# A change to a kernel

A Trainium2 kernel in raw Bass. Each change is traced through the code before it is run; then its result is given, and at the end why.

## The inputs

From the reference program:

~~~python
D_MODEL = 1024
BATCH = 1
SEQ = 256
DEPTH = 2
GRID_W = 64
CTX_LEN = 256
HEAD_DIM = 64
A_Q_HEADS = 8
A_KV_HEADS = 2
B_HEADS = 4
B_KEY_DIM = 128
B_VAL_DIM = 128
HGRN_CHUNK = 32
C_HEADS = 16
NA_ROWS = 8
NA_COLS = 16
D_FF = 2816
CONV_W = 3
ROPE_THETA = 10000.0
Q_BLOCK = 128
EPS = 1e-6
ATTN_SCALE = HEAD_DIM ** -0.5
HGRN_SCALE = B_KEY_DIM ** -0.5
N_EVEN = (DEPTH + 1) // 2
N_ODD = DEPTH // 2
A_Q_W = A_Q_HEADS * HEAD_DIM
A_KV_W = A_KV_HEADS * HEAD_DIM
B_K_W = B_HEADS * B_KEY_DIM
B_V_W = B_HEADS * B_VAL_DIM
EVEN_IN_W = A_Q_W + 2 * A_KV_W + 3 * B_K_W + 2 * B_V_W
EVEN_SPLITS = (A_Q_W, A_Q_W + A_KV_W, A_Q_W + 2 * A_KV_W, A_Q_W + 2 * A_KV_W + B_K_W,
               A_Q_W + 2 * A_KV_W + 2 * B_K_W, A_Q_W + 2 * A_KV_W + 3 * B_K_W,
               A_Q_W + 2 * A_KV_W + 3 * B_K_W + B_V_W)
EVEN_OUT_W = A_Q_W + B_V_W
C_W = C_HEADS * HEAD_DIM
CHUNK = 64
N_BRANCH = 3
POOL_GROUPS = 4
POOL_GW = 128
POOL_W = POOL_GROUPS * POOL_GW
ML_HEADS = 4
ML_DH = 128
def setup_inputs(seed=0):
    out = dict(first_inputs(seed))
    for name, value in second_inputs(seed + 1).items():
        if name != "x":
            out[name + "_2"] = value
    return out
def setup_inputs(seed=0):
    import zlib
    import numpy as np
    out = dict(_drawn_inputs(seed))
    spreads = {}
    factors = {'even_q_norm': 3.875,
     'even_k_norm': 3.469,
     'odd_rpb': 4.942,
     'ml_b_i_2': 64.0,
     'moe_b_router_2': 6.178,
     'ml_norm_g_2': 3.133}
    for name, (base, spread) in spreads.items():
        noise = np.random.default_rng([zlib.crc32(name.encode()), seed]).standard_normal(out[name].shape)
        drawn = base * np.exp(spread * noise) if base else spread * noise
        out[name] = __import__('jax').numpy.asarray(drawn.astype(out[name].dtype))
    for name, factor in factors.items():
        out[name] = (out[name] * factor).astype(out[name].dtype)
    return out
~~~

## The kernel

This version passes the check below. Parts that the changes do not touch are left out, as marked.

~~~python
import numpy as np
import concourse.bass as bass
from concourse import mybir
from contextlib import ExitStack
P = 128
D, T, TC = 1024, 256, 512
KT = D // P
DEPTH = 2
A_HEADS, A_KV, DH = 8, 2, 64
B_HEADS, DK = 4, 128
C_HEADS = 16
GRID_W, NA_ROWS, NA_COLS = 64, 8, 16
D_FF, FT = 2816, 2816 // P
POOL_WINDOWS = (2, 4, 8, 16)
ML_HEADS, FOX_HEADS = 4, 8
# ... lines 16 to 18 left out
NEG = -1e30
CAP = 96
# ... lines 21 to 23 left out
MOD_A = 8
# ... lines 25 to 33 left out
def columns(parts):
    at, out = 0, {}
    for name, width in parts:
        out[name] = at
        at += width
# ... lines 39 to 45 stand in the diff
                 + [(f"n{i}_{l}", KT) for l in range(DEPTH) for i in range(4)]
                 + [("q_norm", 1), ("k_norm", 1), ("out_norm", 1)]
# ... lines 48 to 54 left out
def build(nc, dram, out):
    f32, u8, u32 = mybir.dt.float32, mybir.dt.uint8, mybir.dt.uint32
    ALU, ACT, AX = mybir.AluOpType, mybir.ActivationFunctionType, mybir.AxisListType
# ... lines 58 to 60 left out
    for name, n, _ in STAGES:
# ... lines 62 to 66 left out
    with ctx:
# ... lines 68 to 70 left out
        def S(name):
            if name not in sems:
                sems[name] = ctx.enter_context(nc.semaphore(name))
            return sems[name]
        ring = sb("ring", [P, NSLOT, SLOT])
        X = sb("X", [P, KT, TC])
        H = sb("H", [P, KT, TC])
        Y = sb("Y", [P, KT, TC])
        MIX = sb("MIX", [P, KT, TC])
        PROJ = sb("PROJ", [P, 12288])
        VT = sb("VT", [P, 2560])
        SC = sb("SC", [P, 2048])
        PR = sb("PR", [P, 2, TC])
        PTB = sb("PTB", [P, 2, TC])
# ... lines 85 to 88 left out
        MOD = sb("MOD", [P, DEPTH, 48, 2])
        AB = sb("AB", [P, 4, KT, 2])
        fst = sb("fst", [P, FIRST["_end"]])
        cs = MIX[:, 6, 0:32 * KT].rearrange("p (k c) -> p k c", c=32)
        stat = sb("stat", [P, 16])
        DEC = sb("DEC", [P, 16])
        ST = sb("ST", [P, B_HEADS, P])
        rows = sb("rows", [16, 6, T])
        qw = sb("qw", [P, 1])
        acol = sb("acol", [P, 2, ML_HEADS])
# ... lines 99 to 104 left out
        B = [ctx.enter_context(nc.psum_tensor(f"bank{i}", [P, 512], f32)) for i in range(8)]
        def C(name, width):
            return cst[:, CONSTS[name]:CONSTS[name] + width]
        def W(name, width):
            return par[:, PARAMS[name]:PARAMS[name] + width]
        ident, mean_d, mean_dk, mean_dh = C("ident", P), C("mean_d", P), C("mean_dk", P), C("mean_dh", P)
        ones = C("ones", P)
        eps = C("eps", 1)
        nsel = C("nsel", 12)
# ... lines 114 to 117 left out
        lin_free = S("lin_free")
        class Chain:
            def __init__(self, eng, name):
                self.eng, self.sem, self.n, self.off = eng, S(name), 0, 0
            def __call__(self, ins):
                self.n += 1
                ins.then_inc(self.sem, 1)
# ... lines 125 to 131 left out
        for name, _, _ in STAGES:
            tile_base[name] = tb
# ... lines 134 to 140 stand in the diff
        Q1 = PROJ[:, 0:2048].rearrange("p (k t) -> p k t", t=T)
        V1 = PROJ[:, 6144:10240].rearrange("p (k n) -> p k n", n=D)
        AV = VT[:, 0:512].rearrange("p (k n) -> p k n", n=P)
        BI = VT[:, 512:2560].rearrange("p (k n) -> p k n", n=512)
        P2 = PROJ[:, 0:24 * T].rearrange("p (k t) -> p k t", t=T)
# ... lines 146 to 176 stand in the diff
        def mod_u(n):
# ... lines 178 to 187 stand in the diff
            return MIX[:, 4 + h, T:TC]
# ... lines 189 to 210 left out
        SELW = Y[:, 5, 0:2 * CAP].rearrange("p (j n) -> p j n", n=CAP)
        SELT = Y[0:CAP, 6, 0:T]
        MW = flat(Y[:, 0:3, :]).rearrange("p (h t) -> p h t", h=ML_HEADS)
        MP = flat(Y[:, 3:6, :]).rearrange("p (h t) -> p h t", h=ML_HEADS)
        MH = flat(Y[:, 6:8, :]).rearrange("p (h t) -> p h t", h=ML_HEADS)
# ... lines 216 to 264 left out
        def _(pe):
# ... lines 266 to 281 left out
            def mod_turn(n):
                pe.wait_ge(S("mod_row"), n + 1)
                for t in range(2):
                    mm = pe.matmul(B[5][:, 4 * n + 2 * t:4 * n + 2 * t + 2], MROW[:, n % 2, t * P:(t + 1) * P],
                                   fst[:, FIRST["sel"]:FIRST["sel"] + 2], start=True, stop=True)
                mm.then_inc(S("mod_t"), 1)
            def mod_step(n):
                mod_unit(n)
                if n > MOD_A:
                    mod_turn(n - 1)
# ... lines 292 to 338 left out
            def down(name, width, late):
                h = hid(width)
                with pe.Fori(0, 16 // NSLOT) as it:
                    for j in range(NSLOT // 2):
                        if j == 0:
                            pe.wait_ge(S(late[0]), late[1] - late[2] * (FT - FT // 2))
                        down_tile(base[name] + 2 * j, tile_base[name] + j, j % 2, h, width, FT // 2, it, late=late)
            def gate_tile(l, i):
                w = ring[:, slot_of(base[f"gates{l}"] + i // 2), :].rearrange("p (k n) -> p k n", n=2 * P)
                if i % 2 == 0:
# ... lines 349 to 409 stand in the diff
                    if i >= 2:
                        pe.wait_ge(S("gqa_rt"), i - 1)
                    pe.matmul(B[4 + 2 * (i % 2)][:, 0:TC], mean_dh, MIX[:, i, :], start=True, stop=True).then_inc(S("gqa_ms"), 1)
# ... lines 413 to 469 left out
            def pool(l):
                wg = W(f"w_grp{l}", 4 * P).rearrange("p (g n) -> p g n", n=P)
                pe.wait_ge(S("pool_d"), 4 * l + 4)
                for g in range(4):
                    mm = pe.matmul(B[4 + g // 2][:, (g % 2) * T:(g % 2 + 1) * T], wg[:, g, :], P2[:, g, :], start=True, stop=True)
# ... lines 475 to 499 stand in the diff
                    w = unit(u)[:, 0:12 * P].rearrange("p (b k n) -> p b k n", b=3, n=P)
                    for b, src in enumerate((mix_pool, mix_ml, mix_fox)):
# ... lines 502 to 608 left out
            u0, t0 = base["proj0"], tile_base["proj0"]
# ... lines 610 to 614 left out
                tm_unit(u0 + 11 + j, t0 + 22 + 4 * j, 4)
# ... lines 616 to 622 stand in the diff
            pe.wait_ge(S("hg_mix"), 4)
            wout("wout0", MIX, TC)
# ... lines 625 to 633 left out
            for j in range(4):
                fm_unit(u0 + 4 + j, t0 + 8 + 2 * j, H, TC)
            for j in range(4):
# ... lines 637 to 643 stand in the diff
            pairs("up1", T, ("norm6_out", 0, 1))
            down("down1", T, ("ffn_hid", 2 * FT + 2, 1))
            norm(7, T)
            for l in range(DEPTH):
                norm(8 + 2 * l, T)
                u0, t0 = base[f"tproj{l}"], tile_base[f"tproj{l}"]
# ... lines 650 to 662 stand in the diff
                branch(l)
                wout(f"twout{l}", H[:, :, T:TC], T, ("merged", 8 * l, 1))
# ... lines 665 to 673 left out
        def _(act):
# ... lines 675 to 701 left out
            def conv_ffn(l, width):
# ... lines 703 to 705 left out
                def pair(j, it):
                    act.wait_ge(unit_done, it * NSLOT + (u0 + j + 1))
                    act.wait_ge(S("ffn_hid"), it * NSLOT + (l * FT + j + 1))
                    for t in range(2):
                        col = lambda w: cw[:, bass.ds(it * (4 * NSLOT) + 4 * (t * FT + j) + w, 1)]
                        mm = act.activation(CONV[:, j % 2, t, 0:width], B[(t0 + 2 * j + t) % 4][:, 0:width], ACT.Identity,
                                            bias=col(3), scale=col(1))
# ... lines 713 to 722 left out
            def mod_row(n):
                act.wait_ge(unit_done, mod_u(n) + 1)
                if n >= 2:
                    act.wait_ge(S("mod_t"), n - 1)
                act.activation(MROW[:, n % 2, :], mod_bank(n), ACT.Copy).then_inc(S("mod_row"), 1)
            def gate_tile(l, g):
                if g % 2 == 0:
# ... lines 730 to 736 stand in the diff
                def exps(u):
                    nk = len(ATT[u][5]) * P
# ... lines 739 to 764 stand in the diff
                    act.activation(MIX[:, i, :], proj0(i), ACT.Square).then_inc(S("gqa_sq"), 1)
                if i >= 1:
# ... lines 767 to 769 left out
                    act.activation(GRT[(i - 1) % 2], B[4 + 2 * ((i - 1) % 2)][:, 0:TC], ACT.Sqrt, bias=eps).then_inc(S("gqa_rt"), 1)
# ... lines 771 to 780 left out
            def hgrn_early(i):
                if i == 0:
                    act.wait_ge(lin_free, tile_base["proj0"] + 34 + 4)
                    hgrn_keys(0)
                elif i in (2, 4, 6):
                    soft_part(0, i // 2 - 1)
# ... lines 787 to 805 left out
            def hgrn_norm():
                act.wait_ge(S("hg_done"), 2)
                for h in range(B_HEADS):
                    act.activation(H[:, h, :], B[4 + h][:, :], ACT.Square).then_inc(S("hg_sq"), 1)
                for h in range(B_HEADS):
                    act.wait_ge(S("hg_ms"), h + 1)
                    act.activation(SCv[:, h, :], B[h][:, :], ACT.Sqrt, bias=eps).then_inc(S("hg_rt"), 1)
            def gate_rows(l):
# ... lines 814 to 816 left out
                step(act.activation(rows[0:12, 1, :], rows[0:12, 1, :], ACT.Exp, scale=-1.0))
                act.activation(rows[0:12, 1, :], rows[0:12, 1, :], ACT.Ln, bias=1.0).then_inc(S("ml_ln"), 1)
# ... lines 819 to 833 stand in the diff
                et = 0 if e is None else e * (2 * ET + KT)
# ... lines 835 to 977 left out
        def _(dve):
# ... lines 979 to 1008 left out
            def mod_factors(l, i0, i1):
# ... lines 1010 to 1012 left out
                for i in range(i0, i1):
                    row, pre = FACTORS[i]
                    w = W(f"n{i}_{l}", KT).unsqueeze(2).to_broadcast([P, KT, 2])
                    if pre:
                        ins = dve.scalar_tensor_tensor(out=AB[:, i, :, :], in0=MOD[:, l, row:row + KT, :], scalar=1.0, in1=w,
                                                       op0=ALU.add, op1=ALU.mult)
                    else:
                        ins = dve.tensor_tensor(AB[:, i, :, :], MOD[:, l, row:row + KT, :], w, ALU.mult)
                    step(ins)
            def attention(l):
# ... lines 1023 to 1051 stand in the diff
                for i in range(7):
                    if i < 6:
# ... lines 1054 to 1056 left out
                        dve.scalar_tensor_tensor(out=proj0(i), in0=proj0(i), scalar=qw[:, 0:1] if i < 4 else W("k_norm", 1),
                                                 in1=r, op0=ALU.mult, op1=ALU.mult).then_inc(S("gqa_n"), 1)
# ... lines 1059 to 1061 left out
                        step(dve.tensor_tensor(tmp, B[5 + 2 * ((i - 1) % 2)][:, 0:T], C("sin", T), ALU.mult))
                        step(dve.tensor_tensor(lat, lat, C("cos", T), ALU.mult))
# ... lines 1064 to 1070 left out
            def sums(d, h):
                o, g = (HB[:, h, :], HZ[d][:, h, :]) if d == 0 else (HB[:, h, ::-1], HZ[d][:, h, ::-1])
                ins = dve.tensor_tensor_scan(o, C("reset", TC), g, 0.0, ALU.mult, ALU.add)
                if h == B_HEADS - 1:
                    step(ins)
            def hgrn_early(i):
                if i == 3:
                    dve.wait_ge(lin_free, tile_base["proj0"] + 10 + 4)
                    dve.tensor_scalar(HQ, HQ, float(DK) ** -0.5, None, ALU.mult).then_inc(S("hg_q"), 1)
                elif i == 12:
                    log_forget(0)
                elif 14 <= i < 14 + B_HEADS:
                    sums(0, i - 14)
# ... lines 1084 to 1105 left out
                def products(i):
                    m = LEVELS[i]
                    dve.wait_ge(S("hg_e"), d * (nl - 1) + i)
                    xq, xk = split(HX[i % 3], m)
                    dve.tensor_tensor(xq, xq, split(HQ, m)[0], ALU.mult)
                    dve.tensor_tensor(xk, xk, split(HK, m)[1], ALU.mult).then_inc(S("hg_x"), 1)
# ... lines 1112 to 1180 left out
            def causal_conv(l):
                w = W(f"ml_conv{l}", 32)
                for i in range(8):
                    dve.wait_ge(S("ml_c"), 8 * l + i + 1)
                    u = B[(tile_base[f"tproj{l}"] + 4 + i) % 4]
                    for s in range(1, 4):
                        o = P2[:, 4 + i, s:T]
                        ins = dve.scalar_tensor_tensor(out=o, in0=u[:, 0:T - s], scalar=w[:, 4 * i + 3 - s:4 * i + 4 - s], in1=o,
# ... lines 1189 to 1191 left out
                    ins.then_inc(S("ml_cv"), 1)
            def gate_rows(l):
# ... lines 1194 to 1197 left out
                step(dve.tensor_tensor_scan(bsum, C("ones_row", T)[0:12], z, 0.0, ALU.mult, ALU.add))
# ... lines 1199 to 1235 stand in the diff
                    dve.wait_ge(unit_done, base[f"branch{l}"] + j + 1)
                    dst = (H[:, j, T:TC], PSC[:, 2 * (j % 2), :], PSC[:, 2 * (j % 2) + 1, :])
                    for b in range(3):
                        if j == 0:
                            dve.wait_ge(S("gates_on"), 3 * l + b + 1)
                        dve.tensor_tensor(dst[b], B[(t0 + 3 * j + b) % 4][:, 0:T], G2[:, 8 * b + j, :], ALU.mult).then_inc(lin_free, 1)
                    dve.wait_ge(lin_free, t0 + 3 * j + 3 + 4)
                    step(dve.tensor_tensor(dst[0], dst[0], dst[1], ALU.add))
                    dve.tensor_tensor(dst[0], dst[0], dst[2], ALU.add).then_inc(S("merged"), 1)
            def add_out(name, t0, k, bank, wait):
                dve.wait_ge(unit_done, wait)
                dve.tensor_tensor(X[:, k, 0:T], X[:, k, 0:T], B[bank][:, 0:T], ALU.add).then_inc(lin_free, 1)
# ... lines 1248 to 1326 left out
            for l in range(DEPTH):
# ... lines 1328 to 1333 stand in the diff
                name = f"twout{l}"
# ... lines 1335 to 1379 left out
        def _(pool):
# ... lines 1381 to 1397 left out
            def window_means(l):
                pool.wait_ge(lin_free, tile_base[f"tproj{l}"] + 4 + 4)
                for g, w in enumerate(POOL_WINDOWS):
                    src, s, n = P2[:, g, :], 1, 0
                    while s < w:
# ... lines 1403 to 1405 left out
                        src, s, n = dst, 2 * s, n + 1
                    step(pool.tensor_tensor(PSC[:, 2, :], src, C("rcount", 4 * T)[:, g * T:(g + 1) * T], ALU.mult))
                    step(pool.tensor_tensor(P2[:, g, :], PSC[:, 2, :], P2[:, g, :], ALU.subtract))
# ... lines 1409 to 1422 stand in the diff
            for l in range(DEPTH):
                window_means(l)
    return nc
def constants():
    c = np.zeros((P, CONSTS["_end"]), np.float32)
    def put(name, a):
        c[0:a.shape[0], CONSTS[name]:CONSTS[name] + a.shape[1]] = a
# ... lines 1430 to 1443 left out
    ang = np.concatenate([(t // GRID_W)[None, :].astype(np.float32) * freq[:, None],
                          (t % GRID_W)[None, :].astype(np.float32) * freq[:, None]]).astype(np.float32)
# ... lines 1446 to 1452 stand in the diff
    put("ones_row", np.ones((P, T)))
# ... lines 1454 to 1465 left out
def layout(x):
# ... lines 1467 to 1485 left out
    out["proj0"] = tiles(np.concatenate([aq, *kk, bq, bf, bb, bg, bi, av, av], axis=1))
    out["proj1"] = tiles(f["odd_w_qkv"][0])
    out["wout0"], out["wout1"] = tiles(f["even_w_out"][0]), tiles(f["odd_w_out"][0])
    mods = np.concatenate([tiles(f["w_mod"][l]) for l in range(DEPTH)])
# ... lines 1490 to 1509 left out
    def put(name, a):
        p[0:a.shape[0], PARAMS[name]:PARAMS[name] + a.shape[1]] = a
# ... lines 1512 to 1534 left out
    put("q_norm", np.tile(f["even_q_norm"][0], 2)[:, None])
    put("k_norm", np.tile(f["even_k_norm"][0], 2)[:, None])
# ... lines 1537 to 1546 left out
    dx = c[None, :] - c[:, None] + NA_COLS - 1
# ... lines 1548 to 1554 stand in the diff
    from concourse.bass_utils import run_bass_kernel_spmd
    arrays = layout(inputs)
    nc = bacc.Bacc("TRN2", target_bir_lowering=False, num_devices=1)
    dram = {n: nc.dram_tensor("in_" + n, a.shape, mybir.dt.from_np(a.dtype), kind="ExternalInput").ap() for n, a in arrays.items()}
# ... lines 1559 to 1563 left out
~~~

## The check

Each version is built for the chip and then run in the instruction-level simulator with its race detector on. The run must end, and the outputs must be finite and agree with the reference within bounds. A version can fail by a data race, a semaphore race, a deadlock, NaN or inf, wrong values, a read of memory that it has not written, or a refusal by the build. The simulator fills memory that was never written with NaN and refuses most reads of bytes that still belong to an earlier tile.

## Change 1, to the kernel above

~~~diff
--- before.py
+++ after.py
@@ -39,7 +39,7 @@
     out["_end"] = at
     return out
 CONSTS = columns([("ident", P), ("mean_d", P), ("mean_dk", P), ("mean_dh", P), ("ones", P), ("swap", P),
-                  ("cos", T), ("sin", T), ("reset", TC), ("causal_add", P), ("causal_mul", P), ("nsel", 12),
+                  ("cos", T), ("sin", T), ("reset", TC), ("causal_add", 2 * P), ("causal_mul", P), ("nsel", 12),
                   ("rcount", 4 * T), ("ones_row", T), ("iota", CAP), ("eps", 1)])
 FIRST = columns([("c", KT * 2), ("sel", 2)])
 PARAMS = columns([(f"b_mod{l}", 48) for l in range(DEPTH)]
@@ -134,7 +134,9 @@
             tb += ntiles[name]
         def slot_of(u):
             return u % NSLOT
-        BIAS = PROJ[:, 22 * TC:24 * TC].rearrange("p (h n) -> p h n", h=2)
+        BIAS = PROJ[:, 20 * TC:24 * TC].rearrange("p (s n) -> p s n", n=TC)
+        def bias_slot(v):
+            return BIAS[:, (v + 2) % 4, :]
         def proj0(i):
             return PROJ[:, i * TC:(i + 1) * TC]
         K1 = PROJ[:, 2048:6144].rearrange("p (k t) -> p k t", t=TC)
@@ -146,31 +148,43 @@
         G2 = PROJ[:, 24 * T:48 * T].rearrange("p (k t) -> p k t", t=T)
         V2 = VT[:, 0:2048].rearrange("p (k n) -> p k n", n=D)
         BR = rows[0:12, 3, :]
-        ATT = []
-        for h in range(A_HEADS):
-            lo = DH * (h % 2)
-            g = h // (A_HEADS // A_KV)
+        ATT, ATT_OUT = [], []
+        for hp in range(A_HEADS // 2):
+            g = 2 * hp // (A_HEADS // A_KV)
             for qt in range(4):
-                q = proj0(h // 2)[lo:lo + DH, qt * P:(qt + 1) * P]
                 kt = range(4) if qt < 2 else range(2, 4)
-                k = proj0(4 + g)[lo:lo + DH, kt[0] * P:(kt[-1] + 1) * P]
-                ATT.append((0, h, qt, q, k, [AV[:, j, g * DH:(g + 1) * DH] for j in kt],
-                            MIX[lo:lo + DH, h // 2, qt * P:(qt + 1) * P]))
-        for h in range(C_HEADS):
-            lo = DH * (h % 2)
-            for qt in range(2):
-                ATT.append((1, h, qt, Q1[lo:lo + DH, h // 2, qt * P:(qt + 1) * P], K1[lo:lo + DH, h // 2, :],
-                            [V1[:, j, h * DH:(h + 1) * DH] for j in range(4)],
-                            MIX[lo:lo + DH, h // 2, qt * P:(qt + 1) * P]))
+                for lo in (0, DH):
+                    q = proj0(hp)[lo:lo + DH, qt * P:(qt + 1) * P]
+                    k = proj0(4 + g)[lo:lo + DH, kt[0] * P:(kt[-1] + 1) * P]
+                    ATT.append((0, 2 * hp + lo // DH, qt, q, k, [AV[:, j, g * DH:(g + 1) * DH] for j in kt]))
+                ATT_OUT.append(MIX[:, hp, qt * P:(qt + 1) * P])
+        for qt in range(2):
+            for hp in range(C_HEADS // 2):
+                for lo in (0, DH):
+                    h = 2 * hp + lo // DH
+                    ATT.append((1, h, qt, Q1[lo:lo + DH, hp, qt * P:(qt + 1) * P], K1[lo:lo + DH, hp, :],
+                                [V1[:, j, h * DH:(h + 1) * DH] for j in range(4)]))
+                ATT_OUT.append(MIX[:, hp, qt * P:(qt + 1) * P])
         for l in range(DEPTH):
-            for h in range(FOX_HEADS):
-                lo = DH * (h % 2)
+            for hp in range(FOX_HEADS // 2):
                 for qt in range(2):
-                    ATT.append((2 + l, h, qt, P2[lo:lo + DH, 16 + h // 2, qt * P:(qt + 1) * P],
-                                P2[lo:lo + DH, 20 + h // 2, 0:(qt + 1) * P],
-                                [V2[:, j, 512 + h * DH:512 + (h + 1) * DH] for j in range(qt + 1)],
-                                MIX[lo:lo + DH, 4 + h // 2, T + qt * P:T + (qt + 1) * P]))
+                    for lo in (0, DH):
+                        h = 2 * hp + lo // DH
+                        ATT.append((2 + l, h, qt, P2[lo:lo + DH, 16 + hp, qt * P:(qt + 1) * P],
+                                    P2[lo:lo + DH, 20 + hp, 0:(qt + 1) * P],
+                                    [V2[:, j, 512 + h * DH:512 + (h + 1) * DH] for j in range(qt + 1)]))
+                    ATT_OUT.append(MIX[:, 4 + hp, T + qt * P:T + (qt + 1) * P])
         att_of = [[u for u in range(len(ATT)) if ATT[u][0] == l] for l in range(4)]
+        def pairs_to(l):
+            return (att_of[l][-1] + 1) // 2
+        def score_bank(l, u):
+            return B[u % 4 if l == 1 else u % 2]
+        def turn_bank(l, u):
+            return B[(4 if l == 1 else 2) + u % 2]
+        def fox_bias(h, qt):
+            return X[:, h, T:TC] if qt else MIX[:, h // 2, T + (h % 2) * P:T + (h % 2 + 1) * P]
+        def biased(l, u, nk):
+            return SC[:, (u % 4) * TC:(u % 4) * TC + nk] if l == 1 else H[:, 4 + u % 4, T:T + nk]
         MROW = MIX[:, 7, :].rearrange("p (s t) -> p s t", s=2)
         def mod_bank(n):
             return B[4 + 2 * (n % 2) if n < MOD_A else 4][:, 0:2 * P]
@@ -178,10 +192,18 @@
             return base["mod_a"] + n if n < MOD_A else base["mod_b"] + n - MOD_A
         def mods_at(i):
             n = 48 - MOD_A
-            return range(MOD_A + n * i // 32, MOD_A + n * (i + 1) // 32) if i < 32 else ()
+            return range(MOD_A + n * i // 16, MOD_A + n * (i + 1) // 16) if i < 16 else ()
+        EARLY_G = 8
         def gates_at(i):
-            n = 2 * FOX_HEADS
-            return range(24 * i // n, 24 * (i + 1) // n) if i < n else ()
+            n = FOX_HEADS
+            late = 24 - EARLY_G
+            return range(EARLY_G + late * i // n, EARLY_G + late * (i + 1) // n) if i < n else ()
+        def gates_in_ml(i):
+            return (i,) if i < EARLY_G else ()
+        def gate_bank(i):
+            return B[6 + i % 2 if i < EARLY_G else 4 + i % 2]
+        def ml_bank(what, h):
+            return B[{"bc": 4, "s": 0, "nd": 2}[what] + h % 2]
         def mix_ml(h):
             return MIX[:, h, 0:T]
         def mix_fox(h):
@@ -349,61 +371,68 @@
                     unit(base[f"gates{l}"] + i // 2)
                 pe.wait_ge(lin_free, tile_base[f"gates{l}"] + i + 3)
                 for k in range(KT):
-                    mm = pe.matmul(B[4 + i % 2][:, 0:T], w[:, k, (i % 2) * P:(i % 2 + 1) * P], H[:, k, 0:T], start=k == 0, stop=k == KT - 1)
+                    mm = pe.matmul(gate_bank(i)[:, 0:T], w[:, k, (i % 2) * P:(i % 2 + 1) * P], H[:, k, 0:T], start=k == 0, stop=k == KT - 1)
                 mm.then_inc(S("gate_mm") if i % 2 == 0 else unit_done, 1)
             def attention(l):
                 us = att_of[l]
                 n0 = us[0]
-                def scores(u):
-                    _, h, qt, q, k, v, _ = ATT[u]
-                    if u >= n0 + 2:
-                        pe.wait_ge(S("att_exp"), u - 1)
-                    if l == 1 and qt == 0:
-                        pe.wait_ge(S(f"bias{h % 2}_in"), 16 * (h // 2 + 1))
-                    s, nk = B[u % 2], len(v) * P
-                    mm = pe.matmul(s[:, 0:nk], q, k, start=True, stop=l == 0)
-                    if l == 1:
-                        mm = pe.matmul(s[:, 0:T], ident, BIAS[:, h % 2, qt * T:(qt + 1) * T], start=False, stop=True)
-                    if l >= 2:
-                        pe.matmul(s[:, 0:nk], nsel[0:12, ML_HEADS + h:ML_HEADS + h + 1].to_broadcast([12, P]), BR[:, 0:nk], start=False, stop=False)
-                        mm = pe.matmul(s[:, qt * P:nk], ident, C("causal_add", P), start=False, stop=True)
-                    mm.then_inc(S("att_s"), 1)
+                def scores(p):
+                    for u in (2 * p, 2 * p + 1):
+                        if l == 0 and u >= n0 + 2:
+                            pe.wait_ge(S("att_exp"), u - 1)
+                        if l == 1 and u >= n0 + 4:
+                            pe.wait_ge(S("att_m"), u - 3)
+                        if l >= 2 and u >= n0 + 2:
+                            pe.wait_ge(S("att_m"), u - 1)
+                    for u in (2 * p, 2 * p + 1):
+                        _, _, _, q, k, v = ATT[u]
+                        pe.matmul(score_bank(l, u)[:, 0:len(v) * P], q, k, start=True, stop=True).then_inc(S("att_s"), 1)
                 def turn(u):
                     pe.wait_ge(S("att_p"), u + 1)
                     if u >= n0 + 2:
                         pe.wait_ge(S("att_ptc"), u - 1)
                     for j in range(len(ATT[u][5])):
-                        mm = pe.transpose(B[2 + u % 2][:, j * P:(j + 1) * P], PR[:, u % 2, j * P:(j + 1) * P], ident)
+                        mm = pe.transpose(turn_bank(l, u)[:, j * P:(j + 1) * P], PR[:, u % 2, j * P:(j + 1) * P], ident)
                     mm.then_inc(S("att_t"), 1)
-                def values(u):
-                    v = ATT[u][5]
-                    pe.wait_ge(S("att_ptc"), u + 1)
-                    if u >= n0 + 2:
-                        pe.wait_ge(S("att_oc"), u - 1)
-                    lo = DH * (ATT[u][1] % 2)
-                    for j in range(len(v)):
-                        mm = pe.matmul(B[6 + u % 2][lo:lo + DH, 0:P], v[j], PTB[:, u % 2, j * P:(j + 1) * P],
-                                       start=j == 0, stop=j == len(v) - 1)
+                def values(p):
+                    pe.wait_ge(S("att_ptc"), 2 * p + 2)
+                    if p >= n0 // 2 + 2:
+                        pe.wait_ge(S("att_oc"), p - 1)
+                    n = len(ATT[2 * p][5])
+                    for j in range(n):
+                        for u in (2 * p, 2 * p + 1):
+                            lo = DH * (u % 2)
+                            mm = pe.matmul(B[6 + p % 2][lo:lo + DH, 0:P], ATT[u][5][j], PTB[:, u % 2, j * P:(j + 1) * P],
+                                           start=j == 0, stop=j == n - 1)
                     mm.then_inc(S("att_o"), 1)
-                n = len(us)
-                for i in range(n + 3):
+                p0, n = n0 // 2, len(us) // 2
+                for i in range(n + 2):
+                    mods = mods_at(i) if l == 0 else ()
+                    if i >= 2:
+                        values(p0 + i - 2)
                     if i < n:
-                        scores(us[i])
-                    if l == 0:
-                        for m in mods_at(i)[:1]:
-                            mod_step(m)
-                        if i == 32:
-                            mod_turn(47)
-                    if 2 <= i < n + 2:
-                        turn(us[i - 2])
+                        scores(p0 + i)
+                    for m in mods[:1]:
+                        mod_step(m)
                     if l >= 2:
                         for g in gates_at(i):
                             gate_tile(l - 2, g)
-                    if i >= 3:
-                        values(us[i - 3])
-                    if l == 0:
-                        for m in mods_at(i)[1:]:
+                    if l == 0 and i == n:
+                        mod_turn(47)
+                    if 1 <= i <= n:
+                        turn(us[2 * i - 2])
+                        for m in mods[1:2]:
                             mod_step(m)
+                        turn(us[2 * i - 1])
+                    for m in mods[1 if i == 0 else 2:]:
+                        mod_step(m)
+            def fox_rows(l):
+                pe.wait_ge(S("ml_bm"), l + 1)
+                for h in range(FOX_HEADS):
+                    if h >= 4:
+                        pe.wait_ge(S("fox_dm"), FOX_HEADS * l + h - 3)
+                    pe.matmul(B[4 + h % 4][:, 0:T], nsel[0:12, ML_HEADS + h:ML_HEADS + h + 1].to_broadcast([12, P]), BR[:, 0:T],
+                              start=True, stop=True).then_inc(S("fox_br"), 1)
             def gqa_step(i):
                 if i < 6:
                     pe.wait_ge(S("gqa_sq"), i + 1)
@@ -475,25 +504,53 @@
                 mm.then_inc(S("pool_mm"), 1)
             def mlstm(l):
                 pe.wait_ge(S("ml_rows"), l + 1)
+                pe.wait_ge(S("fox_dm"), FOX_HEADS * (l + 1))
                 for j in range(2):
                     mm = pe.transpose(B[4][:, ML_HEADS * j:ML_HEADS * (j + 1)], rows[0:4, 4, j * P:(j + 1) * P], ident[0:4, 0:4])
                 mm.then_inc(S("ml_at"), 1)
-                for h in range(ML_HEADS):
+                def rows_out(h):
                     if h == 0:
                         pe.wait_ge(S("ml_acol"), l + 1)
-                    pe.matmul(B[4 + h][:, 0:T], nsel[0:4, h:h + 1].to_broadcast([4, P]), rows[0:4, 5, :], start=True, stop=True)
-                    pe.matmul(B[4 + h][:, T:TC], nsel[0:4, h:h + 1].to_broadcast([4, P]), rows[0:4, 2, :], start=True, stop=True).then_inc(S("ml_bc"), 1)
-                    pe.matmul(B[h][:, 0:T], P2[:, 8 + h, 0:P], P2[:, 4 + h, :], start=True, stop=True)
-                    pe.matmul(B[h][:, T:T + P], P2[:, 8 + h, P:T], P2[:, 4 + h, P:T], start=True, stop=True).then_inc(S("ml_s"), 1)
-                for h in range(ML_HEADS):
+                    if h >= 2:
+                        pe.wait_ge(S("ml_w"), ML_HEADS * l + h - 1)
+                    b = ml_bank("bc", h)
+                    pe.matmul(b[:, 0:T], nsel[0:4, h:h + 1].to_broadcast([4, P]), rows[0:4, 5, :], start=True, stop=True)
+                    pe.matmul(b[:, T:TC], nsel[0:4, h:h + 1].to_broadcast([4, P]), rows[0:4, 2, :], start=True, stop=True).then_inc(S("ml_bc"), 1)
+                def scores(h):
+                    if h >= 2:
+                        pe.wait_ge(S("ml_p"), ML_HEADS * l + h - 1)
+                    b = ml_bank("s", h)
+                    pe.matmul(b[:, 0:T], P2[:, 8 + h, 0:P], P2[:, 4 + h, :], start=True, stop=True)
+                    pe.matmul(b[:, T:T + P], P2[:, 8 + h, P:T], P2[:, 4 + h, P:T], start=True, stop=True).then_inc(S("ml_s"), 1)
+                def sums(h):
                     pe.wait_ge(S("ml_p"), ML_HEADS * l + h + 1)
+                    if h >= 2:
+                        pe.wait_ge(S("ml_h"), ML_HEADS * l + h - 1)
+                    b = ml_bank("nd", h)
                     for col, left in ((0, lambda j: V2[:, j, h * P:(h + 1) * P]), (T, lambda j: ones)):
-                        pe.matmul(B[h][:, col:col + T], left(0), MP[:, h, 0:T], start=True, stop=False)
-                        mm = pe.matmul(B[h][:, col + P:col + T], left(1), MP[:, h, T:T + P], start=False, stop=True)
+                        pe.matmul(b[:, col:col + T], left(0), MP[:, h, 0:T], start=True, stop=False)
+                        mm = pe.matmul(b[:, col + P:col + T], left(1), MP[:, h, T:T + P], start=False, stop=True)
                     mm.then_inc(S("ml_nd"), 1)
-                for h in range(ML_HEADS):
+                def means(h):
                     pe.wait_ge(S("ml_sq"), ML_HEADS * l + h + 1)
-                    pe.matmul(B[4 + h][:, 0:T], mean_dk, MW[:, h, 0:T], start=True, stop=True).then_inc(S("ml_ms"), 1)
+                    if h >= 2:
+                        pe.wait_ge(S("ml_rt"), ML_HEADS * l + h - 1)
+                    pe.matmul(ml_bank("bc", h)[:, 0:T], mean_dk, MW[:, h, 0:T], start=True, stop=True).then_inc(S("ml_ms"), 1)
+                rows_out(0)
+                scores(0)
+                rows_out(1)
+                scores(1)
+                for i in range(ML_HEADS + 4):
+                    for g in gates_in_ml(i):
+                        gate_tile(l, g)
+                    if 2 + i < ML_HEADS:
+                        rows_out(2 + i)
+                    if i < ML_HEADS:
+                        sums(i)
+                    if 2 + i < ML_HEADS:
+                        scores(2 + i)
+                    if 4 <= i:
+                        means(i - 4)
             def branch(l):
                 for j in range(KT):
                     u = base[f"branch{l}"] + j
@@ -616,7 +673,7 @@
             pe.wait_ge(S("gqa_rot"), 6)
             pe.wait_ge(lin_free, t0 + 34 + 4)
             attention(0)
-            pe.wait_ge(S("att_oc"), att_of[0][-1] + 1)
+            pe.wait_ge(S("att_oc"), pairs_to(0))
             hgrn(0)
             hgrn(1)
             hgrn_norm()
@@ -637,7 +694,7 @@
                 tm_unit(u0 + 8 + j, t0 + 16 + 4 * j, 4)
             pe.wait_ge(lin_free, t0 + 32 + 4)
             attention(1)
-            pe.wait_ge(S("att_oc"), att_of[1][-1] + 1)
+            pe.wait_ge(S("att_oc"), pairs_to(1))
             wout("wout1", MIX, T)
             norm(5, T)
             norm(6, T)
@@ -650,13 +707,14 @@
                 small_gates(l)
                 for j in range(12):
                     fm_unit(u0 + j, t0 + 2 * j, H, T)
+                fox_rows(l)
                 for j in range(4):
                     tm_unit(u0 + 12 + j, t0 + 24 + 2 * j, 2)
                 pe.wait_ge(lin_free, tile_base[f"gates{l}"] + 4)
                 mlstm(l)
                 pe.wait_ge(S("ml_mix"), 4 * l + 4)
                 attention(2 + l)
-                pe.wait_ge(S("att_oc"), att_of[2 + l][-1] + 1)
+                pe.wait_ge(S("att_oc"), pairs_to(2 + l))
                 pe.wait_ge(lin_free, tile_base[f"gates{l}"] + 24 + 4)
                 pool(l)
                 pe.wait_ge(S("pool_mix"), 4 * l + 4)
@@ -730,7 +788,7 @@
                     act.wait_ge(S("gate_mm"), 12 * l + g // 2 + 1)
                 else:
                     act.wait_ge(unit_done, base[f"gates{l}"] + g // 2 + 1)
-                act.activation(G2[:, g, :], B[4 + g % 2][:, 0:T], ACT.Copy).then_inc(lin_free, 1)
+                act.activation(G2[:, g, :], gate_bank(g)[:, 0:T], ACT.Copy).then_inc(lin_free, 1)
             def attention(l):
                 us = att_of[l]
                 n0 = us[0]
@@ -739,26 +797,37 @@
                     act.wait_ge(S("att_m"), u + 1)
                     if u >= n0 + 2:
                         act.wait_ge(S("att_t"), u - 1)
-                    act.activation(PR[:, u % 2, 0:nk], B[u % 2][:, 0:nk], ACT.Exp, bias=stat[:, u % 4:u % 4 + 1],
+                    src = score_bank(l, u)[:, 0:nk] if l == 0 else biased(l, u, nk)
+                    act.activation(PR[:, u % 2, 0:nk], src, ACT.Exp, bias=stat[:, u % 4:u % 4 + 1], scale=1.0 if l == 0 else -1.0,
                                    accum_out=stat[:, 4 + u % 4:5 + u % 4]).then_inc(S("att_exp"), 1)
                 def turned(u):
                     nk = len(ATT[u][5]) * P
                     act.wait_ge(S("att_t"), u + 1)
                     if u >= n0 + 2:
-                        act.wait_ge(S("att_o"), u - 1)
-                    act.activation(PTB[:, u % 2, 0:nk], B[2 + u % 2][:, 0:nk], ACT.Copy).then_inc(S("att_ptc"), 1)
-                for i in range(len(us) + 1):
-                    if i < len(us):
-                        exps(us[i])
+                        act.wait_ge(S("att_o"), u // 2)
+                    act.activation(PTB[:, u % 2, 0:nk], turn_bank(l, u)[:, 0:nk], ACT.Copy).then_inc(S("att_ptc"), 1)
+                n = len(us) // 2
+                for i in range(n + 1):
+                    if i < n:
+                        exps(us[2 * i])
+                        exps(us[2 * i + 1])
                     if l == 0:
-                        for m in mods_at(i):
+                        for m in mods_at(i)[:1]:
                             mod_row(m)
-                        hgrn_early(i)
+                        hgrn_early(2 * i)
                     if l >= 2:
                         for g in gates_at(i):
                             gate_tile(l - 2, g)
                     if i >= 1:
-                        turned(us[i - 1])
+                        turned(us[2 * i - 2])
+                    if l == 0:
+                        for m in mods_at(i)[1:2]:
+                            mod_row(m)
+                    if i >= 1:
+                        turned(us[2 * i - 1])
+                    if l == 0:
+                        for m in mods_at(i)[2:]:
+                            mod_row(m)
             def gqa_step(i):
                 if i < 6:
                     act.wait_ge(lin_free, tile_base["proj0"] + i + 1 + 4)
@@ -819,15 +888,26 @@
                 act.wait_ge(S("ml_bm"), l + 1)
                 act.activation(rows[0:4, 2, :], rows[0:4, 2, :], ACT.Exp, scale=-1.0).then_inc(S("ml_rows"), 1)
             def mlstm(l):
-                for h in range(ML_HEADS):
+                def weights(h):
                     act.wait_ge(S("ml_w"), ML_HEADS * l + h + 1)
                     act.activation(MW[:, h, :], MW[:, h, :], ACT.Exp).then_inc(S("ml_e"), 1)
-                for h in range(ML_HEADS):
+                def square(h):
                     act.wait_ge(S("ml_h"), ML_HEADS * l + h + 1)
                     act.activation(MW[:, h, 0:T], MH[:, h, :], ACT.Square).then_inc(S("ml_sq"), 1)
-                for h in range(ML_HEADS):
+                def rms(h):
                     act.wait_ge(S("ml_ms"), ML_HEADS * l + h + 1)
-                    act.activation(MP[:, h, 0:T], B[4 + h][:, 0:T], ACT.Sqrt, bias=eps).then_inc(S("ml_rt"), 1)
+                    act.activation(MP[:, h, 0:T], ml_bank("bc", h)[:, 0:T], ACT.Sqrt, bias=eps).then_inc(S("ml_rt"), 1)
+                weights(0)
+                weights(1)
+                for i in range(ML_HEADS + 4):
+                    if 2 + i < ML_HEADS:
+                        weights(2 + i)
+                    for g in gates_in_ml(i):
+                        gate_tile(l, g)
+                    if 2 <= i < ML_HEADS + 2:
+                        square(i - 2)
+                    if 4 <= i:
+                        rms(i - 4)
             def swiglu(name, width, e=None):
                 u0, t0 = base[name], tile_base[name]
                 eu = 0 if e is None else e * PER_E
@@ -1023,29 +1103,43 @@
                 us = att_of[l]
                 def maxima(u):
                     dve.wait_ge(S("att_s"), u + 1)
-                    nk = len(ATT[u][5]) * P
-                    dve.tensor_reduce(stat[:, u % 4:u % 4 + 1], B[u % 2][:, 0:nk], AX.X, ALU.max, negate=True)\
-                       .then_inc(S("att_m"), 1)
+                    _, h, qt, _, _, v = ATT[u]
+                    nk = len(v) * P
+                    s, top = score_bank(l, u)[:, 0:nk], stat[:, u % 4:u % 4 + 1]
+                    if l == 0:
+                        ins = dve.tensor_reduce(top, s, AX.X, ALU.max, negate=True)
+                    else:
+                        if l == 1:
+                            i = u - us[0]
+                            dve.wait_ge(S(f"bias{i % 4}_in"), 16 * (i // 4 + 1))
+                        added = bias_slot(u - us[0]) if l == 1 else fox_bias(h, qt)
+                        ins = dve.tensor_tensor_reduce(biased(l, u, nk), s, added, -1.0, 3e38, ALU.add, ALU.min, top)
+                    ins.then_inc(S("att_m"), 1)
                 def normalise(u):
                     nk = len(ATT[u][5]) * P
                     dve.wait_ge(S("att_exp"), u + 1)
                     step(dve.reciprocal(stat[:, 8 + u % 4:9 + u % 4], stat[:, 4 + u % 4:5 + u % 4]))
                     dve.tensor_scalar(PR[:, u % 2, 0:nk], PR[:, u % 2, 0:nk], stat[:, 8 + u % 4:9 + u % 4], None, ALU.mult)\
                        .then_inc(S("att_p"), 1)
-                def store(u):
-                    dve.wait_ge(S("att_o"), u + 1)
-                    lo = DH * (ATT[u][1] % 2)
-                    dve.tensor_copy(ATT[u][6], B[6 + u % 2][lo:lo + DH, 0:P]).then_inc(S("att_oc"), 1)
-                n = len(us)
-                for i in range(n + 4):
-                    if i < n:
-                        maxima(us[i])
+                def store(p):
+                    dve.wait_ge(S("att_o"), p + 1)
+                    dve.tensor_copy(ATT_OUT[p], B[6 + p % 2][:, 0:P]).then_inc(S("att_oc"), 1)
+                p0, n = us[0] // 2, len(us) // 2
+                for i in range(n + 3):
+                    if l >= 1 and i < n:
+                        maxima(us[2 * i])
+                        maxima(us[2 * i + 1])
                     if 1 <= i <= n:
-                        normalise(us[i - 1])
-                    if i >= 4:
-                        store(us[i - 4])
+                        normalise(us[2 * i - 2])
+                        normalise(us[2 * i - 1])
+                    if l == 0 and i < n:
+                        maxima(us[2 * i])
+                        maxima(us[2 * i + 1])
+                    if i >= 3:
+                        store(p0 + i - 3)
                     if l == 0:
-                        hgrn_early(i)
+                        hgrn_early(2 * i)
+                        hgrn_early(2 * i + 1)
             def gqa_prep():
                 step(dve.tensor_scalar(qw[:, :], W("q_norm", 1), float(DH) ** -0.5, None, ALU.mult))
                 tmp = SC[:, 0:T]
@@ -1199,37 +1293,56 @@
                 step(dve.tensor_tensor(a, rows[0:4, 0, :], bsum[0:4], ALU.subtract))
                 step(dve.tensor_tensor_scan(m, a, a, 0.0, ALU.max, ALU.max))
                 dve.tensor_tensor(rows[0:4, 2, :], bsum[0:4], m, ALU.add).then_inc(S("ml_bm"), 1)
+            def fox_biases(l):
+                for h in range(FOX_HEADS):
+                    dve.wait_ge(S("fox_br"), FOX_HEADS * l + h + 1)
+                    s = B[4 + h % 4]
+                    dve.tensor_tensor(fox_bias(h, 0), s[:, 0:P], C("causal_add", 2 * P)[:, P:], ALU.add)
+                    dve.tensor_tensor(fox_bias(h, 1), s[:, 0:T], C("causal_add", 2 * P), ALU.add).then_inc(S("fox_dm"), 1)
             def mlstm(l):
                 dve.wait_ge(S("ml_at"), l + 1)
                 dve.tensor_copy(acol[:, :, :], B[4][:, 0:2 * ML_HEADS].rearrange("p (a b) -> p a b", a=2)).then_inc(S("ml_acol"), 1)
                 dve.wait_ge(S("ml_acol"), l + 1)
-                for h in range(ML_HEADS):
+                def weights(h):
                     dve.wait_ge(S("ml_bc"), ML_HEADS * l + h + 1)
-                    dve.tensor_copy(MH[:, h, :], B[4 + h][:, T:TC])
-                    dve.tensor_scalar(MW[:, h, 0:T], B[4 + h][:, 0:T], acol[:, 0, h:h + 1], 0.0, ALU.add, ALU.min)
-                    dve.tensor_scalar(MW[:, h, T:T + P], B[4 + h][:, P:T], acol[:, 1, h:h + 1], 0.0, ALU.add, ALU.min)\
+                    b = ml_bank("bc", h)
+                    dve.tensor_copy(MH[:, h, :], b[:, T:TC])
+                    dve.tensor_scalar(MW[:, h, 0:T], b[:, 0:T], acol[:, 0, h:h + 1], 0.0, ALU.add, ALU.min)
+                    dve.tensor_scalar(MW[:, h, T:T + P], b[:, P:T], acol[:, 1, h:h + 1], 0.0, ALU.add, ALU.min)\
                        .then_inc(S("ml_w"), 1)
-                for h in range(ML_HEADS):
+                def products(h):
                     dve.wait_ge(S("ml_e"), ML_HEADS * l + h + 1)
                     dve.tensor_tensor(MW[:, h, 0:P], MW[:, h, 0:P], C("causal_mul", P), ALU.mult)
                     step(dve.tensor_tensor(MW[:, h, T:T + P], MW[:, h, T:T + P], C("causal_mul", P), ALU.mult))
                     dve.wait_ge(S("ml_s"), ML_HEADS * l + h + 1)
-                    dve.scalar_tensor_tensor(out=MP[:, h, :], in0=B[h][:, 0:T + P], scalar=float(DK) ** -0.5, in1=MW[:, h, :],
+                    dve.scalar_tensor_tensor(out=MP[:, h, :], in0=ml_bank("s", h)[:, 0:T + P], scalar=float(DK) ** -0.5, in1=MW[:, h, :],
                                              op0=ALU.mult, op1=ALU.mult).then_inc(S("ml_p"), 1)
-                for h in range(ML_HEADS):
+                def divide(h):
                     dve.wait_ge(S("ml_nd"), ML_HEADS * l + h + 1)
-                    step(dve.scalar_tensor_tensor(out=MH[:, h, :], in0=B[h][:, T:TC], scalar=-1.0, in1=MH[:, h, :],
+                    b = ml_bank("nd", h)
+                    step(dve.scalar_tensor_tensor(out=MH[:, h, :], in0=b[:, T:TC], scalar=-1.0, in1=MH[:, h, :],
                                                   op0=ALU.mult, op1=ALU.min))
-                    step(dve.tensor_tensor(MW[:, h, 0:T], B[h][:, T:TC], MH[:, h, :], ALU.min))
+                    step(dve.tensor_tensor(MW[:, h, 0:T], b[:, T:TC], MH[:, h, :], ALU.min))
                     step(dve.reciprocal(MW[:, h, 0:T], MW[:, h, 0:T]))
-                    dve.scalar_tensor_tensor(out=MH[:, h, :], in0=B[h][:, 0:T], scalar=-1.0, in1=MW[:, h, 0:T],
+                    dve.scalar_tensor_tensor(out=MH[:, h, :], in0=b[:, 0:T], scalar=-1.0, in1=MW[:, h, 0:T],
                                              op0=ALU.mult, op1=ALU.mult).then_inc(S("ml_h"), 1)
-                for h in range(ML_HEADS):
+                def scale(h):
                     dve.wait_ge(S("ml_rt"), ML_HEADS * l + h + 1)
                     step(dve.reciprocal(MP[:, h, 0:T], MP[:, h, 0:T]))
                     step(dve.scalar_tensor_tensor(out=MH[:, h, :], in0=MH[:, h, :], scalar=W(f"ml_g{l}", 4)[:, h:h + 1],
                                                   in1=MP[:, h, 0:T], op0=ALU.mult, op1=ALU.mult))
                     dve.tensor_tensor(mix_ml(h), MH[:, h, :], P2[:, 12 + h, :], ALU.mult).then_inc(S("ml_mix"), 1)
+                weights(0)
+                weights(1)
+                for i in range(ML_HEADS + 4):
+                    if i < ML_HEADS:
+                        products(i)
+                    if 2 + i < ML_HEADS:
+                        weights(2 + i)
+                    if 1 <= i < ML_HEADS + 1:
+                        divide(i - 1)
+                    if 4 <= i:
+                        scale(i - 4)
             def branch(l):
                 t0 = tile_base[f"branch{l}"]
                 for j in range(KT):
@@ -1328,6 +1441,7 @@
                 plain_norm(8 + 2 * l, W(f"mix_g{l}", KT), H, S(f"norm{8 + 2 * l}_out"))
                 gate_rows(l)
                 causal_conv(l)
+                fox_biases(l)
                 mlstm(l)
                 attention(2 + l)
                 branch(l)
@@ -1409,14 +1523,15 @@
                     pool.sem_inc(S("pool_d"), 1)
             pool.sem_inc(S("ffn_hid"), 2)
             pool.dma_start(SC[:, :], dram["level_masks"]).then_inc(S("masks_in"), 16)
-            for h in range(2):
-                pool.dma_start(BIAS[:, h, :], dram["bias"][h]).then_inc(S(f"bias{h}_in"), 16)
+            for v in range(2):
+                pool.dma_start(bias_slot(v), dram["bias"][v]).then_inc(S(f"bias{v % 4}_in"), 16)
             residual(1, TC)
             conv_ffn(0, TC)
             residual(3, TC)
-            for h in range(2, C_HEADS):
-                pool.wait_ge(S("att_s"), att_of[1][0] + 2 * (h - 1))
-                pool.dma_start(BIAS[:, h % 2, :], dram["bias"][h]).then_inc(S(f"bias{h % 2}_in"), 16)
+            for v in range(2, 2 * C_HEADS):
+                if v >= 4:
+                    pool.wait_ge(S("att_m"), att_of[1][0] + v - 3)
+                pool.dma_start(bias_slot(v), dram["bias"][v]).then_inc(S(f"bias{v % 4}_in"), 16)
             residual(5, T)
             conv_ffn(1, T)
             residual(7, T)
@@ -1446,7 +1561,7 @@
     put("cos", np.cos(ang)[i % half])
     put("sin", np.sin(ang)[i % half])
     put("reset", np.broadcast_to((np.arange(TC) % P != 0).astype(np.float32), (P, TC)))
-    put("causal_add", np.where(i[None, :] <= i[:, None], 0.0, NEG))
+    put("causal_add", np.concatenate([np.zeros((P, P)), np.where(i[None, :] <= i[:, None], 0.0, NEG)], axis=1))
     put("causal_mul", (i[:, None] <= i[None, :]).astype(np.float32))
     put("nsel", -np.eye(12))
     put("rcount", np.broadcast_to(np.concatenate([1.0 / np.minimum(t + 1, w) for w in POOL_WINDOWS])[None, :], (P, 4 * T)))
@@ -1548,7 +1663,9 @@
     inside = (c[None, :] >= start[:, None]) & (c[None, :] < start[:, None] + NA_COLS)
     bias = np.full((C_HEADS, T, T), NEG, np.float32)
     bias[:, inside] = f["odd_rpb"][0][:, dy[inside], dx[inside]]
-    out["bias"] = np.ascontiguousarray(bias.reshape(C_HEADS, 2, P, T).transpose(0, 2, 1, 3)).reshape(C_HEADS, P, 2 * T)
+    padded = np.zeros((2, C_HEADS, P, TC), np.float32)
+    padded[:, :, :, 0:T] = bias.reshape(C_HEADS, 2, P, T).transpose(1, 0, 2, 3)
+    out["bias"] = padded.reshape(2 * C_HEADS, P, TC)
     return out
 def kernel(**inputs):
     import concourse.bacc as bacc
~~~

### Trace

1. The hunks, in order.
 - CONSTS: `causal_add` grows to 2P columns.
 - BIAS: four TC-wide slots over PROJ 10240..12288, reached through `bias_slot(v)`, `(v + 2) % 4`.
 - ATT: now holds head pairs. `ATT_OUT` has one entry per pair, and layer 1 runs query tile outermost. New helpers are `pairs_to`, `score_bank`, `turn_bank`, `fox_bias` and `biased`.
 - `mods_at`: spread over 16 trips instead of 32. Gates get `EARLY_G` and `gate_bank`; mLSTM banks go through `ml_bank`.
 - PE: `gate_tile`, `attention` (pair loop, `mod_step` moved between the turns), `fox_rows`, `mlstm` in software-pipelined form, and `pairs_to` waits on `att_oc`.
 - ACT: `attention` (two `exps` per trip, `mod_row` split around `turned`) and `mlstm`.
 - DVE: `maxima` with the bias added, `store` per pair, `fox_biases`, `mlstm`.
 - Pool: bias DMAs on four semaphores. Host: `causal_add` and `bias` arrays.

2. Constants and bias shape. `causal_add` is zeros(P, P) beside the mask, giving [P, 2P]. `fox_bias(h, 0)` uses columns P:, the diagonal mask, and query tile 1 uses all 2P: keys 0..127 free, 128..255 masked. This matches nk = 128 and 256. `padded` is (2, 16, P, 512) reshaped to 32 slabs, index qt*16 + h. ATT for layer 1 goes qt, hp, lo, so `u - us[0]` equals qt*16 + h. The shapes and order agree.

3. Bias slots. v = 0, 1 go to slots 2, 3, at PROJ 11264..12288, the place of the old BIAS. v = 2, 3 go to slots 0, 1, at 10240..11264, which were `proj0(20)` and `proj0(21)`. Those DMAs are issued after `residual(3, TC)` on the pool queue, and V1 ends at 10240. For v = 4 the wait is `att_m` >= base + 1, so maxima of unit 0 has ended, and it was the reader of slot 2. For v = 31 the wait is base + 28, which covers unit 27. Each slot has its own semaphore, and the DVE waits 16 * (i // 4 + 1): 16 for i = 0, 128 for i = 31. That is eight DMAs per semaphore, so the counts meet.

4. Layer 1 reuse of `SC`. Can `maxima(u)` overwrite `SC` slot u % 4 before `exps(u - 4)` has read it? At trip i the DVE writes units 2i, 2i+1. At trip i-1 `normalise` waited `att_exp` for 2i-4 and 2i-3. The line `dve.wait_ge(S("att_exp"), u + 1)` closes it.

5. The pair handshake without the mods, layer 0. PE trip i: `values(i-2)`, `scores(i)`, `turn(2i-2)`, `turn(2i-1)`. `scores(1)` waits `att_exp` >= 1, 2, which ACT gives at trip 0. `normalise(0)` and `normalise(1)` follow on the DVE at trip 1 before `maxima(2)`, so `turn(0)` and `turn(1)` get `att_p` 1 and 2. `values(0)` at trip 2 needs `att_ptc` 2, from ACT's trip 1. Without the mods this order has no cycle.

6. The mods in layer 0. n = 40, so `mods_at(0)` is range(8, 10), or 8, 9; `mods_at(1)` is range(10, 13), or 10, 11, 12; `mods_at(15)` is range(45, 48). On PE at trip 0, `mods[:1]` issues `mod_step(8)`. No turn is done, and `mods[1 if i == 0 else 2:]` issues `mod_step(9)`, whose `mod_turn(8)` waits `mod_row` >= 9. ACT trip 0 runs `exps(0)` and `exps(1)`, with no `att_t` wait as u < 2, then `mod_row(8)` and `mod_row(9)`. Trip 0 passes on these waits, and `mod_row` then stands at 10.

7. Trip 1 on PE, in program order: `scores(1)`; `mod_step(10)`, with `mod_turn(9)` waiting `mod_row` >= 10, met; `turn(0)`; then `for m in mods[1:2]: mod_step(m)`, which is `mod_step(11)`; then `turn(us[2 * i - 1])`, which is `turn(1)`. Since 11 > MOD_A = 8, `mod_step(11)` runs `mod_turn(10)`, whose first line is `pe.wait_ge(S("mod_row"), n + 1)`: `mod_row` >= 11. That needs ACT's `mod_row(10)`.

8. Trip 1 on ACT, in program order: `exps(us[2])`, `exps(us[3])`, then `for m in mods_at(i)[:1]: mod_row(m)`, which is `mod_row(10)`. In `exps(3)`, u = 3 >= n0 + 2 = 2, so `act.wait_ge(S("att_t"), u - 1)` asks `att_t` >= 2. Each `turn` adds one, so this needs `turn(0)` and `turn(1)`.

9. Does anything break the ring? PE stands before `turn(1)`, waiting for `mod_row` 11. ACT stands before `mod_row(10)`, waiting for `att_t` 2. Could another `turn` supply `att_t`? Layer 0 starts at unit 0, and only `turn(0)` precedes on PE. Could PE run `turn(1)` past the wait? The Trainium skill gives each engine its own instruction stream, and PE reorders only by pulling LDWEIGHTS ahead while MATMULs keep program order. The transpose is a matmul behind a wait in that stream. Could `mod_row` count higher? Each `mod_row(n)` adds one, and 0..9 make ten. The ring stays closed.

10. Comparison with the removed loop: it issued `turn(us[i - 2])` and `values` before `mods[1:]`, while `exps(i)` needed only turn i-2. That left `mod_row` of the trip reachable. The new position between the two turns, together with both `exps` ahead of the first row, is what closes the cycle.

11. Remaining places, briefly. ATT_OUT per pair covers 128 partitions, as the two `values` halves write 0..63 and 64..127 of one bank. `att_o` >= u // 2 for `turned(u)` covers pair p-1, whose PTB slots are reused. In `mlstm`, `rows_out(2)` overwrites bank 4 after `ml_w` 1, and `sums(2)` waits `ml_h` 1; on the DVE `divide(0)` comes at trip 1, ahead of the need. Bodies of `mod_unit` and `unit` are left out; for the ring they can only add waits to PE.

12. Weighing. The ring in steps 7 to 9 is met on every schedule, at trip 1 of the first attention, before the layer 1, fox or mLSTM changes run. The forecast is that PE and ACT will wait on each other for ever.

Verdict before the run: it deadlocks (chance of passing: 3 in 100).

### Result

The version deadlocked.

~~~text
DeadlockException: Deadlock detected!
simulate(): machine quiescent with 62 timeline(s) still parked — deadlock:
  core 0 I-12067: parked on SemWait { wait: SyncWait { sync_type: semaphore, id: 236, ant_name: Some("norm1_scaled"), wait_mode: sem_ge_imm, wait_value: Some(2), wait_reg: None }, receive_overhead_ns: 35 }
  core 0 I-12421: parked on SemWait { wait: SyncWait { sync_type: semaphore, id: 104, ant_name: Some("unit_done"), wait_mode: sem_ge_reg, wait_value: None, wait_reg: Some("SP_tmp_154") }, receive_overhead_ns: 0 }
  core 0 I-1476: parked on SemWait { wait: SyncWait { sync_type: semaphore, id: 113, ant_name: Some("mod_row"), wait_mode: sem_ge_imm, wait_value: Some(11), wait_reg: None }, receive_overhead_ns: 29 }
[cut]
~~~

## Trying a fix

Steps 7 to 9 found this fault. The parked `mod_row` wait for 11 is inside `mod_step(11)`, ahead of `turn(1)`. The `norm1_scaled` and `unit_done` lines are other waits; the message is cut before any `att_t` line. A repair must issue both turns before the second mod step.

~~~diff
--- before.py
+++ after.py
@@ -422,8 +422,6 @@
                     if 1 <= i <= n:
                         turn(us[2 * i - 2])
-                        for m in mods[1:2]:
-                            mod_step(m)
                         turn(us[2 * i - 1])
-                    for m in mods[1 if i == 0 else 2:]:
+                    for m in mods[1:]:
                         mod_step(m)
             def fox_rows(l):
~~~

`turn(0)` and `turn(1)` now precede `mod_step(11)`, so ACT passes `exps(3)` and reaches `mod_row(10)`. `mod_step(12)` needs `mod_row` 12, which ACT gives after `turned(0)`; `mod_row(12)` then has its unit and `mod_t` 11. Later trips repeat this order, and counts, banks and unit order stay the same. The remaining risk is a second fault in the bias, fox or mLSTM parts, or in the `hgrn_early` branches. Chance of passing: 83 in 100.

The patched version passed the check.

The run confirms that the order with both turns ahead of the second mod step ends with right values; the patched version was not run on a chip. This cures the fault and gives up only the mod step between the two turns. The statement ahead of the patch that a repair "must issue both turns before the second mod step" is too strong: ACT could instead issue `mod_row(10)` between `exps(2)` and `exps(3)`, since `exps(2)` asks only `att_t` 1.

## Why change 1 failed

The rule that decides the case is that an engine stopped at a wait issues nothing behind it in its own stream. It comes from the code's waits together with the Trainium skill's account of one instruction stream per engine. The old loop issued one unit per trip, and its `exps` needed a turn that PE issued before that trip's `mods[1:]`. A chip would hang too, as PE and ACT would both wait for ever.

The trace in hindsight. The forecast was right. Steps 7 and 8 decided it, and step 9 closed the ring. Step 9's ten earlier rows rest partly on left-out calls for 0 to 7; the parked value agrees with them. Step 7 leaned on the unseen `mod_unit`, which step 11 notes can, for the ring, only add PE waits. The deadlock settled the ring only; the bias slots, the reuse of `SC` and the mLSTM order, closed in steps 3, 4 and 11, come later and stand in the patched version, which passed. The fox rows stand there too, but the trace checked only the shape of their mask, in step 2, and not their waits.

To carry over. When a loop is regrouped to handle two units per trip, list each engine's waits and increments in the new program order and check that no engine needs the second unit's signal before giving a signal that the other engine waits on ahead of that second unit; where one does, two buffers are too few for that order. The work between the two units can move behind both, or the other engine can give its signal between its own two units.
